# A change to a kernel

A Trainium2 kernel in Tile. Each change is traced through the code before it is run; then its result is given, and at the end why.

## The inputs

From the reference program:

~~~python
D_MODEL = 1024
BATCH = 1
SEQ = 512
DEPTH = 2
N_MIXERS = 2
N_A = (DEPTH + N_MIXERS - 1) // N_MIXERS
N_B = DEPTH // N_MIXERS
RWKV_HEAD = 64
RWKV_HEADS = D_MODEL // RWKV_HEAD
D_DECAY_LORA = max(32, int(round(1.8 * D_MODEL ** 0.5 / 32)) * 32)
D_AAA_LORA = max(32, int(round(1.8 * D_MODEL ** 0.5 / 32)) * 32)
D_MV_LORA = max(32, int(round(1.3 * D_MODEL ** 0.5 / 32)) * 32)
D_GATE_LORA = max(32, int(round(0.6 * D_MODEL ** 0.8 / 32)) * 32)
GN_EPS = RWKV_HEAD * 1e-5
ATT_HEADS = 16
ATT_HEAD_DIM = D_MODEL // ATT_HEADS
KV_LATENT = 128
IDX_HEADS = 8
IDX_DIM = 64
TOPK_MAX = 256
TOPK_DIV = 4
Q_BLOCK = 128
DSA_PROJ = ATT_HEADS * ATT_HEAD_DIM + KV_LATENT + IDX_HEADS * IDX_DIM + IDX_DIM + IDX_HEADS
REL_BUCKETS = 32
REL_MAX_DIST = 128
FFN_HIDDEN = -(-8 * D_MODEL // (3 * 256)) * 256
DEEPNORM_ALPHA = (2 * DEPTH) ** 0.25
DEEPNORM_BETA = (8 * DEPTH) ** -0.25
LN_EPS = 1e-5
DEPTH_2 = 1
HEAD_DIM = 64
N_HEADS_NSA = 8
N_KV_NSA = 2
N_HEADS_FOX = 8
def setup_inputs(seed=0):
    out = dict(first_inputs(seed))
    for name, value in second_inputs(seed + 1).items():
        if name != "x":
            out[name + "_2"] = value
    return out
def setup_inputs(seed=0):
    import zlib
    import numpy as np
    out = dict(_drawn_inputs(seed))
    spreads = {}
    factors = {'rwkv_w1': 8.0,
     'rwkv_w2': 8.0,
     'rwkv_a1': 4.354,
     'rwkv_a2': 4.32,
     'rwkv_k_k': 8.0,
     'rwkv_k_a': 6.0,
     'rwkv_lnx_g': 8.0,
     'rwkv_lnx_b': 5.192,
     'dsa_kv_norm': 6.871,
     'q_norm_nsa_2': 4.349,
     'k_norm_cmp_2': 7.334,
     'k_norm_slc_2': 7.906,
     'k_norm_win_2': 7.759,
     'cmp_pos_k_2': 8.0,
     'cmp_pos_v_2': 5.118,
     'q_norm_fox_2': 3.458,
     'k_norm_fox_2': 3.029,
     'ffn2_norm_2': 4.147,
     'ple_gate_norm_2': 26.316,
     'ple_norm_2': 10.834}
    for name, (base, spread) in spreads.items():
        noise = np.random.default_rng([zlib.crc32(name.encode()), seed]).standard_normal(out[name].shape)
        drawn = base * np.exp(spread * noise) if base else spread * noise
        out[name] = jnp.asarray(drawn.astype(out[name].dtype))
    for name, factor in factors.items():
        out[name] = (out[name] * factor).astype(out[name].dtype)
    return out
~~~

## The kernel

This version passes the check below. Parts that the changes do not touch are left out, as marked.

~~~python
from contextlib import ExitStack, contextmanager
from itertools import chain
import math
import numpy as np
import concourse.bass as bass
import concourse.tile as tile
from concourse import mybir
F32 = mybir.dt.float32
F32R = mybir.dt.float32r
BF = mybir.dt.bfloat16
AF = mybir.ActivationFunctionType
OP = mybir.AluOpType
AX = mybir.AxisListType
PSUM = bass.MemoryType.PSUM
DRAM = bass.MemoryType.DRAM
T = 512
D = 1024
NT = 4
KD = 8
FH = 2816
NH = FH // 128
EMH = math.exp(-0.5)
ALPHA = 4.0 ** 0.25
VECT = (["adab%d_%d" % (l, i) for l in range(2) for i in range(6)]
# ... lines 25 to 27 left out
ROWS = (["k_k", "k_a", "r_k", "lnx_g", "lnx_b"]
        + ["gt%d_%d" % (l, i) for l in range(2) for i in range(2)]
        + ["lng%d" % i for i in range(4)] + ["lnb%d" % i for i in range(4)] + ["plen"])
def host_consts():
    c = {}
    p = np.arange(128)
    c["ident"] = np.eye(128)
    c["cumu"] = np.where((p[:, None] // 64 == p[None, :] // 64) & (p[:, None] <= p[None, :]), -EMH, 0.0)
    s = p[:, None] % 64
    t = np.arange(64)[None, :]
    c["maska"] = np.concatenate([s < t] * 2 + [s <= t] * 2, 1)
    c["eye0"] = p[:, None] == t
    s = p[:, None] % 32
    t = np.arange(32)[None, :]
    for m in (1, 2, 4, 8, 16):
        c["lev%d" % m] = (s // (2 * m) == t // (2 * m)) & (s // m % 2 == 0) & (t // m % 2 == 1)
    c["eye32"] = s == t
    c["half"] = np.stack([p % 64 < 32, p % 64 >= 32], 1)
    t = np.arange(64)[None, :]
    s = p[:, None] % 64
    c["pair"] = (s == t) | (s == t // 32 * 32 + 31) & (t % 32 != 31)
    c["sel"] = np.broadcast_to(p[:, None] % 32 == 0, (128, 128))
    c["pcol"] = np.where(p[:, None] // 64 == np.arange(2)[None, :], -EMH, 0.0)
    c["mhalf"] = np.full((128, 8), -0.5)
    f = np.float32
    inv = f(500000.0) ** (-np.arange(0, 16, 2).astype(f) / f(16))
    ang = (np.arange(4)[None, :, None] * 128 + p[:, None, None]).astype(f) * inv
    cs, sn = np.cos(ang), np.sin(ang)
    c["cos"] = np.concatenate([cs, cs], 2).reshape(128, 64)
    c["sin"] = np.concatenate([-sn, sn], 2).reshape(128, 64)
    return c
def t5_onehot():
    f = np.float32
    n = 255 - np.arange(384)
    ok = (n >= 0) & (n < 128)
    nf = np.maximum(n, 1).astype(f)
    large = 16 + (np.log(nf / f(16)) / f(math.log(128 / 16)) * f(16)).astype(np.int32)
    b = np.where(n < 16, n, np.minimum(large, 31))
    k = np.arange(32)[:, None]
    return (((k == b) * 8.0 - (k == 31) * 8.0) * ok).astype(f)
_HC = host_consts()
CONST_OFF = {}
_o = 0
for _k, _v in _HC.items():
    CONST_OFF[_k] = (_o, _v.shape[1])
    _o += _v.shape[1]
CONST_W = _o
def pipe(gens, gap, filler=None, steps=1):
    gens = list(gens)
    live = []
    n = due = 0
    while gens or live:
        if gens and (n % gap == 0 or not live):
            live.append(gens.pop(0))
            n = 0
        n += 1
        for g in list(live):
            try:
                next(g)
            except StopIteration:
                live.remove(g)
        if filler is not None:
            due += steps
            while due >= 1:
                next(filler, None)
                due -= 1
    for _ in filler or ():
        pass
GAP = 10
STEPS = 1.6
NU = 4
MGAP = 2
MSTEPS = 1
CSTEPS = 1
FSTEPS = 2
LAG = 4
PTH = 4
PT = 3
EAT = 8
MNW = 4
PN = 8
PF = 3
AGAP = 4
TB = {"tmp": 12, "tc": 3, "ldR": 2, "ldK": 2, "ldV": 2, "ldG": 2, "th": 2, "uv": 3, "P": 6, "rn": 2, "bs": 2, "mn": 2,
      "vr": 2, "BK": 4, "bv": 5, "T1": 4, "FB": 1, "Nf": 3, "N": 2, "lev": 2, "Xt": 2, "X": 2, "Z": 3, "XF": 2}
CROWS = ("k_k", "k_a", "r_k", "lnx_b", "lnx_g")
class Net:
    def __init__(self, ctx, tc, I, out, dbg=None):
        self.ctx, self.tc, self.nc, self.I, self.out = ctx, tc, tc.nc, I, out
        self.dbg = dbg or {}
        nc = self.nc
        self.cp = ctx.enter_context(tc.tile_pool(name="cp", bufs=1))
        self.zp = ctx.enter_context(tc.tile_pool(name="zp", bufs=1))
        self.zh = self.zp.tile([128, KD, T], F32R, name="zh")
        self.zl = self.zp.tile([128, KD, T], F32R, name="zl")
        self.gp = ctx.enter_context(tc.tile_pool(name="gp", bufs=1))
        self.xp = ctx.enter_context(tc.tile_pool(name="xp", bufs=1))
        self.x = self.xroom(F32)
        self.rp = ctx.enter_context(tc.tile_pool(name="rp", bufs=1))
        self.gates = {}
        self.fins, self.live = [], []
        self.bn = {}
        self.lp = None
        self.share = self.nsplit = 0
        self.dp = ctx.enter_context(tc.tile_pool(name="dp", bufs=1, space=DRAM))
        self.xsave = self.dp.tile([128, NT, D], F32, name="xsave")
    def xroom(self, dt):
        return self.xp.tile([128, NT, D], dt, tag="x", name="x")
    def tick(self):
        for q in (self.fins, self.live):
            for g in list(q):
                if next(g, self) is self:
                    q.remove(g)
    def settle(self, left=0):
        while len(self.fins) > left:
            for _ in self.fins.pop(0):
                pass
    def finish(self):
        while self.live:
            self.tick()
    def ps(self, shape=(128, 512), dt=F32, tag="ps"):
        return self.pp.tile(list(shape), dt, tag=tag, name=tag, bufs=self.pb[tag])
    @contextmanager
    def banks(self, name, **pb):
        self.pb = pb
        with self.tc.tile_pool(name=name, bufs=8, space=PSUM) as self.pp:
            yield
    def setup(self):
        nc, I = self.nc, self.I
        self.cT = self.cp.tile([128, KD], F32, name="cT")
        nc.sync.dma_start(self.cT, I["cT"])
        self.vect = self.cp.tile([128, len(VECT), KD], F32, name="vect")
        nc.sync.dma_start(self.vect, I["vect"])
        ct = self.cp.tile([128, CONST_W], F32, name="consts")
        nc.sync.dma_start(ct, I["consts"])
        self.c = {k: ct[:, o:o + w] for k, (o, w) in CONST_OFF.items()}
        self.modT = self.cp.tile([128, 2, 6, KD], F32, name="modT")
        self.condb = self.cp.tile([128, KD, 32], F32, name="condb")
        cond = self.cp.tile([128, KD], F32, name="cond")
        nc.scalar.activation(cond, self.cT, AF.Silu)
        nc.vector.tensor_copy(self.condb, cond[:, :, None].to_broadcast([128, KD, 32]))
    def vec(self, name):
        return self.vect[:, VECT.index(name), :]
    def raw(self, src):
        n, out = src.shape[-1], []
        for h in range(0, n, 1024):
            r = self.rp.tile([128, 1024], F32, tag="raw", name="raw", bufs=4)
            self.nc.sync.dma_start(r[:, :min(n - h, 1024)], src[:, h:min(n, h + 1024)])
            out.append(r)
        return out
    def wslot(self, src, into=None):
        nc = self.nc
        n = src.shape[-1]
        out = []
        for h, r in enumerate(self.raw(src)):
            e = min(1024, n - h * 1024)
            hi, lo = into[h] if into else self.piece()
            self.split(r[:, :e], hi[:, :e], lo[:, :e])
            out.append((hi, lo))
        return out
    def piece(self):
        return tuple(self.wh.tile([128, 1024], F32R, tag=n, name=n, bufs=self.nw) for n in ("whi", "wlo"))
    def split(self, r, hi, lo):
        nc = self.nc
        nc.scalar.copy(hi, r)
        self.nsplit += 1
        if self.share and self.nsplit % self.share == 0:
            nc.gpsimd.tensor_tensor(lo, r, hi, op=OP.subtract)
        else:
            nc.vector.tensor_sub(lo, r, hi)
    def mm3(self, out, wh, wl, xh, xl, first, last):
        mm = self.nc.tensor.matmul
        mm(out, wh, xh, start=first, stop=False)
        mm(out, wh, xl, start=False, stop=False)
        mm(out, wl, xh, start=False, stop=last)
    def row(self, pool, name, eng=None, **k):
        t = pool.tile([128, D], F32, name="row_" + name, **k)
        i = ROWS.index(name)
        (eng or self.nc.gpsimd).dma_start(t, self.I["rows"][i:i + 1, :].to_broadcast([128, D]))
        return t
    def ada_chunk(self, l, ch):
# ... lines 209 to 216 left out
        row = self.gp.tile([128, 512], F32, tag="adarow", name="adarow", bufs=2)
# ... lines 218 to 235 left out
    def gate(self, l, part):
        key = (l, part)
        if key not in self.gates:
            self.gates[key] = self.row(self.gp, "gt%d_%d" % (l, part // 5), tag="gate", bufs=2)
        return self.gates[key]
    def ada(self, *chunks):
        for l, ch in chunks:
            yield from self.ada_chunk(l, ch)
    def rkv_tile(self, pool, p, q, t, w, xh, xl):
        o = self.ps((128, 256), tag="fil" if "fil" in self.pb else "ps")
        for k in range(KD):
            ws = slice((k % 4) * 256, (k % 4) * 256 + 256)
            wh, wl = w[k // 4]
            self.mm3(o, xh[:, k], xl[:, k], wh[:, ws], wl[:, ws], k == 0, k == KD - 1)
            if k % 2:
                yield
        f = pool.tile([128, 256], F32, tag="rkvo", name="rkvo", bufs=2)
        self.nc.scalar.copy(f, o)
        self.nc.sync.dma_start(self.rkv[p, q, t], f)
    def rwkv_proj(self):
        nc, tc, I = self.nc, self.tc, self.I
        self.rkv = self.dp.tile([3, 4, NT, 128, 256], F32, name="rkv")
        self.sag = self.dp.tile([3, NT, 128, 4, 256], F32, name="sag")
        self.xsd = self.dp.tile([2, 128, KD, 256], F32R, name="xsd")
        with ExitStack() as s:
            self.wh = s.enter_context(tc.tile_pool(name="wh0", bufs=1))
            self.nw, self.share = 4, 3
            pa = s.enter_context(tc.tile_pool(name="rwa", bufs=1))
            hinT = pa.tile([128, KD, T + 1], F32, name="hinT")
            xxT = pa.tile([128, KD, T], F32, name="xxT")
# ... lines 266 to 280 left out
            def modulate(ks, hf):
                for k in ks:
                    h = hinT[:, k, 1 + 256 * hf:257 + 256 * hf]
                    nc.scalar.activation(h, h, AF.Identity, scale=self.modT[:, 0, 1, k:k + 1],
                                         bias=self.modT[:, 0, 0, k:k + 1])
                    nc.vector.tensor_sub(xxT[:, k, half[hf]], hinT[:, k, 256 * hf:256 * hf + 256], h)
# ... lines 287 to 292 left out
            def mixed(p, hf, out=None):
# ... lines 294 to 298 left out
                for kq in range(2):
                    f = pa.tile([128, 4, 256], F32, name="xsf", bufs=2)
# ... lines 301 to 304 left out
                    if out == "dram":
                        hi, lo = (pa.tile([128, 4, 256], F32R, name=n, bufs=1) for n in ("xsh", "xsl"))
# ... lines 307 to 314 left out
            hwt = pa.tile([128, T], F32, name="hw")
            hw, hg2 = hwt[:65, :], hwt[96:, :]
            ha = pa.tile([65, T], F32, name="ha")
            hg = pa.tile([128, T], F32, name="hg")
            nc.gpsimd.memset(hwt, 1.0)
            nc.gpsimd.memset(ha, 1.0)
            w2t = pa.tile([128, D], F32, name="w2")
            w2, g2b = w2t[:65, :], w2t[96:, :]
            a2 = pa.tile([65, D], F32, name="a2")
            g2 = pa.tile([128, D], F32, name="g2")
# ... lines 325 to 340 left out
            for hf in range(2):
# ... lines 342 to 353 left out
                for t in (2 * hf, 2 * hf + 1):
                    tk = slice(t * 128, (t + 1) * 128)
                    for i, prods in enumerate((((hw, w2),), ((ha, a2),), ((hg, g2), (hg2, g2b)))):
                        for n in range(2):
# ... lines 358 to 361 left out
                            f = pa.tile([128, 512], F32, name="sago", bufs=2)
                            nc.scalar.activation(f, o, AF.Sigmoid if i < 2 else AF.Copy)
                            nc.sync.dma_start(self.sag[i, t, :, 2 * n:2 * n + 2], f.rearrange("p (q j) -> p q j", q=2))
            def tiles(p, q, hf, w, xs):
                for t in range(2):
                    tk = slice(t * 128, (t + 1) * 128)
                    for _ in self.rkv_tile(pa, p, q, 2 * hf + t, w, xs[0][:, :, tk], xs[1][:, :, tk]):
                        pass
# ... lines 370 to 389 left out
        nc, I = self.nc, self.I
# ... lines 391 to 412 left out
    def ple_proj(self, pool, w):
        nc, I = self.nc, self.I
        self.pes = self.dp.tile([4, NT, 128, 256], F32, name="pes")
        self.pss = self.cp.tile([128, NT, 4], F32, name="pss")
        self.wslot(I["ple_wp"], w)
        yield
        for t in range(NT):
            if t % 2 == 0:
                p, = self.raw(I["pT"])
                p = p.rearrange("p (k t) -> p k t", k=2)[:, :, t * 128:t * 128 + 256]
                ph, pl = (pool.tile([128, 2, 256], F32R, name=n, bufs=1) for n in ("ph", "pl"))
# ... lines 424 to 426 left out
            for q in range(4):
# ... lines 428 to 432 left out
                f = pool.tile([128, 256], F32, tag="rkvo", name="pe", bufs=2)
# ... lines 434 to 436 left out
    def rwkv(self):
        nc, tc, I = self.nc, self.tc, self.I
        with ExitStack() as s:
            pe = s.enter_context(tc.tile_pool(name="rwe", bufs=1))
            rows = [pe.tile([128, D], F32, name=n) for n in CROWS]
            with self.banks("pp1", ps=6, acc=2):
                self.rwkv_proj()
            with self.banks("pp2", ps=5, acc=2, fil=1):
                self.rwkv_core(s, s.enter_context(tc.tile_pool(name="rwc", bufs=1)), rows)
    def rwkv_core(self, s, pl, rows):
        nc, tc, I, c = self.nc, self.tc, self.I, self.c
        mm = nc.tensor.matmul
        kkb, kab, rkb, lbb, lgb = rows
        u = s.enter_context(tc.tile_pool(name="rwu", bufs=4))
        W = 256
        def tmp(n="tmp"):
            return u.tile([128, W], F32, tag=n, name=n, bufs=TB[n])
        def hv(t):
            return t.rearrange("p (h j) -> p h j", h=4)
        def bc(ap, n=64):
            return ap[:, :, None].to_broadcast([ap.shape[0], ap.shape[1], n])
        h2 = (slice(0, 64), slice(64, 128))
        quads = [slice(32 * g, 32 * g + 32) for g in range(4)]
        SV = [pl.tile([128, 2, 4, 64], F32, name="SV%d" % i) for i in range(4)]
        U0 = [[pl.tile([128, 4, 64], F32, name="U0_%d%d" % (i, k)) for k in range(2)] for i in range(2)]
        T2 = [pl.tile([128, 4, 2, 64], F32, name="T2_%d" % i) for i in range(NU)]
# ... lines 463 to 472 left out
        def ut(shape, name, tag=None):
            return u.tile(list(shape), F32, tag=tag or name, name=name, bufs=TB[tag or name])
        def unit(tt, hq):
# ... lines 476 to 485 left out
            R, K, V = [ut([128, W], n) for n in ("ldR", "ldK", "ldV")]
# ... lines 487 to 511 left out
            P = ut([64, 4, 2], "P")
# ... lines 513 to 538 left out
            BK = ut([128, 2, W], "BK")
# ... lines 540 to 553 left out
            FB = ut([64, 4, 2, 128], "FB")
# ... lines 555 to 589 left out
            N = ut([128, 4, 32], "N")
# ... lines 591 to 593 left out
            def blk(name):
                return ut([128, 4, 32], name)
            def level(m):
                n = blk("lev")
                nc.gpsimd.tensor_tensor(n, N, c["lev%d" % m][:, None, :].to_broadcast([128, 4, 32]), op=OP.mult)
                return n
# ... lines 600 to 604 left out
            for m in (2, 4, 8, 16):
# ... lines 606 to 611 left out
                Z = blk("Z")
# ... lines 613 to 626 left out
            XF = ut([128, 4, 64], "XF")
# ... lines 628 to 680 left out
            G = ut([128, W], "ldG")
# ... lines 682 to 718 left out
    def weights(self, name, nw=6):
        self.nw = nw
        return self.tc.tile_pool(name=name, bufs=1)
    def rest(self, upto):
        nc, tc, I, ctx = self.nc, self.tc, self.I, self.ctx
        with self.weights("wh1") as self.wh, ExitStack() as st:
            with self.banks("pp3", ps=6, acc=2):
                with tc.tile_pool(name="ep0", bufs=1) as self.lp:
# ... lines 727 to 739 left out
            with self.banks("pp5", ps=6, acc=2):
                with tc.tile_pool(name="ep1", bufs=1) as self.lp:
# ... lines 742 to 755 left out
        with self.banks("pp8", ps=6, acc=2), self.weights("wh3") as self.wh, tc.tile_pool(name="ep3", bufs=1) as self.lp:
# ... lines 757 to 759 left out
    def dump(self, name, upto, at):
        if upto == at and name in self.dbg:
            self.nc.sync.dma_start(self.dbg[name], self.x)
    def ln_fold(self, l, i):
        nc = self.nc
        part = (4, 3) if i == 0 else (1, 0)
        m = l if i == 0 else l + 1
        sc, sh = (self.modT[:, m, p, :] for p in part)
        A = self.xp.tile([128, KD], F32, tag="foldA", name="foldA", bufs=2)
        B = self.xp.tile([128, KD], F32, tag="foldB", name="foldB", bufs=2)
        n = 2 * l + i
        nc.vector.tensor_mul(A, self.vec("lng%d" % n), sc)
        nc.vector.tensor_mul(B, self.vec("lnb%d" % n), sc)
        nc.vector.tensor_add(B, B, sh)
        return A, B
# ... lines 775 to 793 left out
    def tz(self, name):
        if name == "zf":
            return self.gp.tile([128, 512], F32, tag="adarow", name=name, bufs=2)
        if self.lp is None:
            return self.gp.tile([128, D], F32, tag="gate", name=name, bufs=2)
        return self.lp.tile([128, D], F32, tag=name, name=name, bufs=2)
    def stats(self, t, h, y):
        if h == 0:
            self.bn[t] = self.lp.tile([128, 2, 6], F32, tag="bnst", name="bnst", bufs=5)
        self.nc.vector.bn_stats(self.bn[t][:, h, :], self.x[:, t, h * 512:(h + 1) * 512])
    def moments(self, t, eps):
        mv = self.lp.tile([128, 2], F32, tag="bnmv", name="bnmv", bufs=2)
        self.nc.vector.bn_aggr(mv, self.bn[t])
        rs = self.lp.tile([128, 2], F32, tag="bnrs", name="bnrs", bufs=2)
        self.nc.vector.tensor_scalar_add(rs[:, 0:1], mv[:, 1:2], eps)
        self.nc.gpsimd.tensor_tensor(rs[:, 0:1], rs[:, 0:1], self.c["mhalf"][:, 0:1], op=OP.pow)
        self.nc.vector.tensor_scalar_mul(rs[:, 1:2], mv[:, 0:1], -1.0)
        return rs
# ... lines 812 to 815 left out
        def half(t, h, y):
            s = slice(h * 512, (h + 1) * 512)
            nc.vector.tensor_mul(y, y, gt[:, s])
            x = self.x[:, t, s]
            nc.vector.scalar_tensor_tensor(x, x, ALPHA, y, op0=OP.mult, op1=OP.add)
        def fin(t):
            if not rows:
                rows.extend(self.row(self.lp, nm % n, tag="lnrow", bufs=2) for nm in ("lng%d", "lnb%d"))
            x = self.x[:, t, :]
            rs = self.moments(t, 1e-5)
            nc.vector.tensor_mul(rs[:, 1:2], rs[:, 1:2], rs[:, 0:1])
            nc.scalar.activation(x[:, :512], x[:, :512], AF.Identity, scale=rs[:, 0:1], bias=rs[:, 1:2])
            nc.vector.tensor_scalar(x[:, 512:], x[:, 512:], rs[:, 0:1], rs[:, 1:2], op0=OP.mult, op1=OP.add)
            yield
            self.to_zT(t, x, A, B)
            yield
        def affine():
            for t in range(NT):
                x = self.x[:, t, :]
                for h, eng in ((0, nc.vector), (1, nc.vector)):
                    s = slice(h * 512, (h + 1) * 512)
                    eng.tensor_tensor(x[:, s], x[:, s], rows[0][:, s], op=OP.mult)
                    eng.tensor_tensor(x[:, s], x[:, s], rows[1][:, s], op=OP.add)
                if i == 0:
                    nc.sync.dma_start(self.xsave[:, t, :], x)
# ... lines 841 to 862 left out
    def ffn(self, wgu, wd, ends, after=None):
# ... lines 864 to 890 left out
        def gate_up(js):
# ... lines 892 to 904 left out
            for j in js:
                pg, pu = ps[j]
                h = self.fp.tile([128, T], F32, tag="hid", name="hid", bufs=2)
# ... lines 908 to 910 left out
        def keep(j, h):
            hh = self.fp.tile([128, T], F32R, tag="hidh", name="hidh", bufs=5)
            hl = self.fp.tile([128, T], F32R, tag="hidl", name="hidl", bufs=5)
            nc.scalar.copy(hh, h)
            nc.vector.tensor_sub(hl, h, hh)
            hid[j] = (hh, hl)
        zs = [self.fp.tile([128, 4, 4, 256], F32R, name=n) for n in ("zsh", "zsl")]
# ... lines 918 to 935 left out
        def gate_up7(j, tail):
# ... lines 937 to 952 left out
            def prod(o, p, h, z, first):
                for k in range(4):
                    s = slice(h * 512 + k * 128, h * 512 + k * 128 + 128)
                    for i, (x, y) in enumerate(((p[0], z[0]), (p[0], z[1]), (p[1], z[0]))):
                        nc.tensor.matmul(o, x[:, s], y[k], start=first and k + i == 0, stop=k + i == 5,
                                         skip_group_check=not first)
            h, g = (self.fp.tile([128, 2, 256], F32, tag=n, name=n, bufs=2) for n in ("hid", "hid2"))
# ... lines 960 to 972 left out
            def rest():
                prod(u, p1, 0, zt(1), False)
                nc.scalar.copy(g[:, 1], u)
                yield
                prod(u, p3, 0, zt(2), False)
                nc.scalar.activation(h, h, AF.Silu)
                nc.vector.tensor_add(g[:, 1], g[:, 1], g[:, 0])
                nc.vector.tensor_mul(h[:, 0], h[:, 0], u)
                nc.vector.tensor_mul(h[:, 1], h[:, 1], g[:, 1])
                keep(j, h.rearrange("p i t -> p (i t)"))
# ... lines 983 to 986 left out
        for _ in sums():
# ... lines 988 to 996 left out
        for _ in tail:
            pass
        down(len(groups) - 1)
    def block_ffn(self, l, fin, after):
        nc = self.nc
        with self.tc.tile_pool(name="fp", bufs=1) as self.fp:
            gt = self.gate(l, 5)
            def first(t, h, y):
                if t == 0 and h == 0:
                    self.x = self.xroom(F32)
                nc.scalar.copy(self.x[:, t, h * 512:(h + 1) * 512], y)
            def mid(t, h, y):
                a = self.x[:, t, h * 512:(h + 1) * 512]
                nc.vector.tensor_add(a, a, y)
            def before(t):
                x = self.tz("zn")
                nc.sync.dma_start(x, self.xsave[:, t, :])
                for h in range(2):
                    s = slice(h * 512, (h + 1) * 512)
                    a = self.x[:, t, s]
                    nc.vector.tensor_mul(a, a, gt[:, s])
                    nc.vector.scalar_tensor_tensor(a, x[:, s], ALPHA, a, op0=OP.mult, op1=OP.add)
            def last(t, h, y):
                s = slice(h * 512, (h + 1) * 512)
                a = self.x[:, t, s]
                nc.vector.tensor_mul(y, y, gt[:, s])
                nc.vector.tensor_add(a, a, y)
            self.ffn(self.I["gu%d" % l], self.I["wd%d" % l], (first, mid, last, before, fin), after)
    def add_x(self, t, h, y, scale=1.0):
        x = self.x[:, t, h * 512:(h + 1) * 512]
        self.nc.vector.scalar_tensor_tensor(x, y, scale, x, op0=OP.mult, op1=OP.add)
    def half_ffn(self, i, fin):
        def end(t, h, y):
            self.add_x(t, h, y, 0.5)
        with self.tc.tile_pool(name="fp", bufs=1) as self.fp:
            self.ffn(self.I["gu2_%d" % i], self.I["wd2_%d" % i], (end, end, end, lambda t: None, fin))
    def rstd(self, ss, n, eps=1e-6):
        nc = self.nc
        nc.vector.tensor_scalar(ss, ss, 1.0 / n, eps, op0=OP.mult, op1=OP.add)
        nc.gpsimd.tensor_tensor(ss, ss, self.c["mhalf"][:, :1].to_broadcast([128, ss.shape[1]]), op=OP.pow)
    def rms(self, name):
        nc = self.nc
        sums = {}
        def part(t, h, room):
            if h == 0:
                sums[t] = self.xp.tile([128, 2], F32, tag="rmss", name="rmss", bufs=5)
            nc.scalar.activation(room, self.x[:, t, h * 512:(h + 1) * 512], AF.Square, accum_out=sums[t][:, h:h + 1])
        def fin(t):
            zn, ss = self.tz("zn"), sums[t]
            x, rs = self.x[:, t, :], ss[:, 0:1]
            nc.vector.tensor_add(rs, rs, ss[:, 1:2])
            self.rstd(rs, D)
            for h in range(2):
                s = slice(h * 512, (h + 1) * 512)
                nc.scalar.activation(zn[:, s], x[:, s], AF.Copy, scale=rs)
            yield
            yield
            self.to_zT(t, zn, self.vec(name))
# ... lines 1055 to 1060 left out
        def fin(t):
            if not rows:
                rows.extend(self.row(self.lp, nm, tag="lnrow", bufs=2) for nm in ("lng3", "lnb3"))
            rs = self.moments(t, 1e-5)
            room = self.tz("zn")
            for h in range(2):
                s = slice(h * 512, (h + 1) * 512)
                x = self.x[:, t, s]
                nc.vector.scalar_tensor_tensor(x, x, rs[:, 1:2], rows[0][:, s], op0=OP.add, op1=OP.mult)
                nc.vector.scalar_tensor_tensor(x, x, rs[:, 0:1], rows[1][:, s], op0=OP.mult, op1=OP.add)
                then.part(t, h, room[:, s])
            yield from then(t)
        fin.part = self.stats
        return fin
    def mixer(self):
        nc, tc, I, c = self.nc, self.tc, self.I, self.c
        with ExitStack() as st:
            m = st.enter_context(tc.tile_pool(name="mp", bufs=1))
            self.qa = m.tile([128, 8, T], F32R, name="qa")
            self.kn = [m.tile([128, 2, 2, T], F32R, name="kn%d" % b) for b in range(2)]
            self.vn = [m.tile([128, NT, 128], F32, name="vn%d" % b) for b in range(2)]
            self.qf, self.kf = (m.tile([128, 4, T], F32, name=n) for n in ("qf", "kf"))
            self.vf = m.tile([128, NT, 512], F32, name="vf")
            self.mp = m
            self.tok = [m.tile([128, 16, 2, 32], F32, tag="tok", name="tok", bufs=2) for b in range(2)]
            self.kc = m.tile([128, 2, 2, 32], F32R, name="kc")
            self.vc = m.tile([128, 2, 4, 64], F32, name="vc")
            nc.gpsimd.memset(self.vc, 0.0)
            self.ga = m.tile([128, NT, 24], F32, name="ga")
            self.lf = m.tile([128, NT, 2, 32], F32, name="lf")
            self.gain = m.tile([128, 6, 64], F32, name="gain")
            nc.gpsimd.dma_start(self.gain, I["hgain"][None].to_broadcast([128, 6, 64]))
            self.gcol = m.tile([128, 2], F32, name="gcol")
# ... lines 1094 to 1098 left out
            with self.weights("wh2", MNW) as self.wh, tc.tile_pool(name="mt", bufs=1) as self.mt:
                self.mix_proj(filler)
            self.mix_att(filler)
    def heads(self, x, y, n, gain=None):
        nc, mt = self.nc, self.mt
        hv = lambda a: a.rearrange("p (h j) -> p h j", h=n)
        sq = self.gp.tile([128, n * 64], F32, tag="adarow", name="hsq", bufs=2)
        ss = mt.tile([128, n], F32, tag="hss", name="hss", bufs=3)
        nc.scalar.activation(sq, x, AF.Square)
        nc.vector.reduce_sum(ss, hv(sq), axis=AX.X)
        self.rstd(ss, 64)
        nc.vector.tensor_mul(hv(y), hv(x), ss[:, :, None].to_broadcast([128, n, 64]))
        if gain is not None:
            nc.gpsimd.tensor_tensor(hv(y), hv(y), self.gain[:, gain:gain + 1, :].to_broadcast([128, n, 64]), op=OP.mult)
    def rope(self, y, n, t):
        nc, mt = self.nc, self.mt
        x = y.rearrange("p (h j) -> p h j", h=n)
        a, b = (mt.tile([128, n, 16], F32, tag="rp%d%d" % (n, i), name="rp", bufs=2) for i in range(2))
        cs, sn = (self.c[k][:, None, t * 16:t * 16 + 16] for k in ("cos", "sin"))
        g = (nc.vector if n == 2 else nc.gpsimd).tensor_tensor
        g(a, x[:, :, :16], cs.to_broadcast([128, n, 16]), op=OP.mult)
        g(b[:, :, :8], x[:, :, 8:16], sn[:, :, :8].to_broadcast([128, n, 8]), op=OP.mult)
        g(b[:, :, 8:], x[:, :, :8], sn[:, :, 8:].to_broadcast([128, n, 8]), op=OP.mult)
        g(x[:, :, :16], a, b, op=OP.add)
    def mix_proj(self, filler):
        nc, I, c, mt = self.nc, self.I, self.c, self.mt
# ... lines 1125 to 1137 left out
        def flip(src, n, tag="ps"):
            pt = self.ps((128, n, 128), tag=tag)
            for i in range(n):
                nc.tensor.transpose(pt[:, i, :], src[:, i * 128:(i + 1) * 128], c["ident"])
            return pt
        def keys(b, x, t, tk):
            k = mt.tile([128, 128], F32, name="kst", bufs=2)
            self.heads(x, k, 2, 2 + b)
            self.rope(k, 2, t)
            kd = mt.tile([128, 2, 2, 64], F32, name="kd", bufs=2)
            nc.vector.tensor_copy(kd, k.rearrange("p (g j) -> p g j", g=2)[:, :, None, :].to_broadcast([128, 2, 2, 64]))
            yield
            yield
            pt = flip(kd.rearrange("p g e j -> p (g e j)"), 2)
            nc.scalar.copy(self.kn[b][:, 0, :, tk], pt)
            nc.vector.tensor_sub(self.kn[b][:, 1, :, tk], pt, self.kn[b][:, 0, :, tk])
        toks = [self.ps(tag="acc") for _ in range(2)]
        def kv(t, o, tk):
            y = mt.tile([128, 256], F32, name="kvt", bufs=2)
# ... lines 1157 to 1173 left out
        def qn(t, o, tk):
            y = mt.tile([128, 512], F32, name="qt", bufs=3)
            self.heads(o, y, 8, 0)
            self.rope(y, 8, t)
            yield
            yield
            yield
            pt = flip(y, 4)
            for e in range(2):
                hs, ls = slice(64 * e, 64 * e + 64), slice(64 - 64 * e, 128 - 64 * e)
                nc.scalar.copy(self.qa[hs, e::2, tk], pt[hs])
                nc.vector.tensor_sub(self.qa[ls, e::2, tk], pt[hs], self.qa[hs, e::2, tk])
        def kw(t, o, tk):
# ... lines 1187 to 1195 left out
            a = mt.tile([128, NT, 8], F32, name="fa")
# ... lines 1197 to 1209 left out
    def fox_proj(self):
        nc, I, c = self.nc, self.I, self.c
# ... lines 1212 to 1214 left out
        def flip(y, dst, tk, i):
            pt = self.ps((128, 2, 128), tag="fil")
            for k in range(2):
                nc.tensor.transpose(pt[:, k, :], y[:, k * 128:(k + 1) * 128], c["ident"])
            nc.scalar.activation(dst[:, :, tk], pt, AF.Copy, scale=self.gcol[:, i:i + 1])
            yield
        sets = [(q, p) for q in range(2) for p in range(3)]
        def split(r, g):
            self.split(r[g], *ws[g])
# ... lines 1224 to 1228 left out
        for (q, p), after in zip(sets, sets[1:] + [None]):
            for t in range(NT):
# ... lines 1231 to 1247 left out
                else:
                    y = self.gp.tile([128, 256], F32, tag="gate", name="qt", bufs=2)
# ... lines 1250 to 1257 left out
        nc, I, c = self.nc, self.I, self.c
# ... lines 1259 to 1313 left out
    def mix_att(self, filler):
        nc, tc, I, c = self.nc, self.tc, self.I, self.c
        mm = nc.tensor.matmul
        with ExitStack() as st:
            w = st.enter_context(tc.tile_pool(name="ma", bufs=1))
            on, of = (w.tile([128, NT, T], F32, name=n) for n in ("on", "of"))
            idb = w.tile([128, 128], BF, name="idb2")
            nc.vector.tensor_copy(idb, c["ident"])
            mb = w.tile([128, 128], BF, name="mb")
# ... lines 1323 to 1325 left out
            mc = w.tile([128, NT, 32], F32, name="mcm")
# ... lines 1327 to 1329 left out
            cs = w.tile([128, T], F32R, name="cs")
            hs8 = w.tile([128, 8], F32R, name="hs8")
            def sums():
                tri = w.tile([128, T], F32, tag="pn", name="tri", bufs=PN)
# ... lines 1334 to 1344 left out
                cl = w.tile([128, T], F32R, tag="pn", name="cl", bufs=PN)
# ... lines 1346 to 1349 left out
            def soft(o, n, p, sm):
                mx = w.tile([128, 1], F32, tag="mx", name="mx", bufs=4)
                nc.vector.reduce_max(mx, o[:, :n], axis=AX.X)
                nc.vector.tensor_scalar_mul(mx, mx, -0.125)
                nc.scalar.activation(p[:, :n], o[:, :n], AF.Exp, scale=0.125, bias=mx, accum_out=sm)
            def flip(t, ps):
                k = NT // (t + 1)
                for i in range(0, len(ps), k):
                    pt = self.ps((128, k, t + 1, 128))
                    for e, p in enumerate(ps[i:i + k]):
                        for j in range(t + 1):
                            nc.tensor.transpose(pt[:, e, j, :], p[:, j * 128:(j + 1) * 128], c["ident"])
                    n = min(k, len(ps) - i)
                    th = w.tile([128, k, t + 1, 128], F32, tag="pT", name="pT", bufs=PT)
                    turn[0] += 1
                    (nc.vector.tensor_copy if turn[0] % 2 == 0 else nc.scalar.copy)(th[:, :n], pt[:, :n])
                    yield [th[:, e] for e in range(n)]
            def logits(t, *parts):
                n = (t + 1) * 128
                o = self.ps()
                for i, (q, k) in enumerate(parts):
                    mm(o[:, :n], q, k[:, :n], start=(i == 0), stop=(i == len(parts) - 1))
                    if i == 0:
                        mm(o[:, n - 128:n], idb, mb, start=False, stop=False)
                return o
            compressed, turn = set(), [0]
            count = {(k, t): 0 for k in (0, 4) for t in range(NT)}
            def cmp(t):
                tk = slice(t * 128, (t + 1) * 128)
                pc = w.tile([128, 8, 32], F32, tag="pc", name="pc", bufs=2)
# ... lines 1380 to 1387 left out
                mx = w.tile([128, 8], F32, tag="mxc", name="mxc", bufs=2)
# ... lines 1389 to 1392 left out
                sm = w.tile([128, 8], F32, tag="smc", name="smc", bufs=2)
# ... lines 1394 to 1401 left out
                pct = self.mp.tile([128, 2, 128], F32, tag="tok", name="pct", bufs=2)
# ... lines 1403 to 1413 left out
            def gate(t):
                return self.ga[:, t, :].rearrange("p (h b) -> p h b", b=3)
            def nsa(t, i):
# ... lines 1417 to 1420 left out
                sm = w.tile([128, 2, 2], F32, tag="sm", name="sm", bufs=4)
                for b in range(2):
                    for e in range(2):
# ... lines 1424 to 1426 left out
                        p = w.tile([128, T], F32, tag="pn", name="pn", bufs=PN)
# ... lines 1428 to 1452 left out
            def fox(t, i):
# ... lines 1454 to 1458 left out
                sm = w.tile([128, 2], F32, tag="smf", name="smf", bufs=4)
                for e in range(2):
# ... lines 1461 to 1463 left out
                    p = w.tile([128, T], F32, tag="pf", name="pf", bufs=PF)
# ... lines 1465 to 1482 left out
            def norm(t, y, k0):
# ... lines 1484 to 1488 left out
                sq = w.tile([128, T], F32, tag="pn", name="nsq", bufs=PN)
                rs = w.tile([128, 1], F32, tag="nrs", name="nrs", bufs=2)
# ... lines 1491 to 1511 left out
    def ple(self):
        nc, I = self.nc, self.I
        with self.tc.tile_pool(name="ple", bufs=1) as p:
            row = self.row(p, "plen")
            rs = p.tile([128, NT], F32, name="ers")
            nc.vector.reduce_sum(rs, self.pss, axis=AX.X)
            self.rstd(rs, D)
            ee = [p.tile([128, D], F32, name="ee%d" % t) for t in range(NT)]
# ... lines 1520 to 1523 left out
            def half(t, n, y):
                s = slice(n * 512, (n + 1) * 512)
                g = p.tile([128, 512], F32, name="pg", bufs=3)
                nc.scalar.activation(g, y, AF.Sigmoid)
                nc.vector.tensor_mul(g, g, ee[t][:, s])
                nc.vector.tensor_add(g, g, self.x[:, t, s])
                nc.sync.dma_start(self.out[0, t * 128:(t + 1) * 128, s], g)
            self.out_proj(I["ple_wg"], (half, None))
    def proj_tiles(self, ws):
        os = [self.ps() for _ in ws]
        part = len(ws) > 1
        for ci, c in enumerate((slice(0, 256), slice(256, 512)) if part else (slice(0, 512),)):
            if part:
                self.settle(2 - 2 * ci)
            for o, w in zip(os, ws):
                for k in range(KD):
                    s = slice(k * 128, (k + 1) * 128)
                    self.mm3(o[:, c], w[0][:, s], w[1][:, s], self.zh[:, k, c], self.zl[:, k, c], k == 0, k == KD - 1)
                self.tick()
        return os
    def dsa_bias(self):
        nc = self.nc
        self.toep = self.dp.tile([16, 128, 384], F32, name="toep")
        with self.tc.tile_pool(name="tb", bufs=1) as p:
            rb = p.tile([32, 16], F32, name="rb")
            oh = p.tile([32, 384], F32, name="oh")
# ... lines 1550 to 1553 left out
            r = p.tile([16, 384], F32, name="toer")
            nc.scalar.copy(r, o[:16, :384])
            nc.gpsimd.dma_start(self.toep, r[:, None, :].to_broadcast([16, 128, 384]))
    def dsa_proj(self, st, outs):
        nc, tc, I, c = self.nc, self.tc, self.I, self.c
        pa = st.enter_context(tc.tile_pool(name="dsa", bufs=1))
        o = self.op = {}
        def new(name, shape, dt=F32):
            o[name] = pa.tile(list(shape), dt, name=name)
            return o[name]
# ... lines 1564 to 1566 left out
        qT, kt = new("qT", [128, 8, T]), new("kt", [128, NT, 128])
        kfh, kfl = new("kfh", [128, T], F32R), new("kfl", [128, T], F32R)
        o["masks"] = [pa.tile([128, (t + 1) * 128], BF, name="mask%d" % t) for t in range(NT)]
        idb, kidx = new("idb", [128, 128], BF), new("kidx", [128, T])
        wi, qi = new("wi", [128, NT, 8]), new("qi", [128, 4, T])
        masks = o["masks"]
        o["ready"] = [0]
        op, mm = o, nc.tensor.matmul
        def index():
            for t in range(1, NT):
                n = (t + 1) * 128
                w = pa.tile([128, T], F32, tag="work", name="work", bufs=1)[:, :n]
                for h in range(8):
                    hs = slice(64 * (h % 2), 64 * (h % 2) + 64)
                    o = self.ps()
                    mm(o[:, :n], qi[hs, h // 2, t * 128:n], kidx[hs, :n], start=True, stop=True)
                    rl = o
                    nc.scalar.activation(rl[:, :n], o[:, :n], AF.Relu)
                    if h == 0:
                        nc.vector.tensor_scalar(w, rl[:, :n], wi[:, t, h:h + 1], 0.0, op0=OP.mult, op1=OP.add)
                    else:
                        nc.vector.scalar_tensor_tensor(w, rl[:, :n], wi[:, t, h:h + 1], w, op0=OP.mult, op1=OP.add)
                    yield
                d = w[:, n - 128:]
                nc.gpsimd.affine_select(d, d, pattern=[[-1, 128]], compare_op=OP.is_ge, fill=-1e30,
                                        base=0, channel_multiplier=1)
                yield
                for r in range(16):
                    m8 = pa.tile([128, 8], F32, tag="m8", name="m8", bufs=2)
                    nc.vector.max(m8, w)
                    nc.vector.match_replace(w, m8, w, -3e38)
                    if r % 2:
                        yield
                nc.vector.tensor_scalar(masks[t], w, -2.9e38, -1e30, op0=OP.is_gt, op1=OP.mult)
                op["ready"][0] = t
                yield
        nc.gpsimd.memset(masks[0], 0.0)
        nc.gpsimd.affine_select(masks[0], masks[0], pattern=[[-1, 128]], compare_op=OP.is_ge, fill=-1e30,
                                base=0, channel_multiplier=1)
        o["index"] = index()
        with tc.tile_pool(name="idx", bufs=1) as pi:
            nkv = pi.tile([128, 128], F32, name="nkv")
            nc.gpsimd.dma_start(nkv, I["kv_norm"].to_broadcast([128, 128]))
            kv = pi.tile([128, T], F32, name="kv")
            nc.scalar.copy(kv, outs[0])
            nc.vector.tensor_copy(kidx[:64], outs[1][:64])
            nc.scalar.copy(kidx[64:], outs[1][:64])
            wT = pi.tile([128, T], F32, name="wT")
            nc.vector.tensor_copy(wT[64:72], outs[1][64:72])
            for j in range(4):
                (nc.vector.tensor_copy if j % 2 else nc.scalar.copy)(qi[:, j, :], outs[2 + j])
            nc.vector.tensor_copy(idb, c["ident"])
            def latent():
                pt = self.ps((128, NT, 128), tag="acc")
                for t in range(NT):
                    nc.tensor.transpose(pt[:, t, :], kv[:, t * 128:(t + 1) * 128], c["ident"])
                sq = pi.tile([128, 128], F32, name="ksq", bufs=2)
                ss = pi.tile([128, NT], F32, name="kss")
                for t in range(NT):
                    nc.scalar.activation(sq, pt[:, t, :], AF.Square, accum_out=ss[:, t:t + 1])
                self.rstd(ss, 128)
                yield
                for t in range(NT):
                    nc.vector.scalar_tensor_tensor(kt[:, t, :], pt[:, t, :], ss[:, t:t + 1], nkv,
                                                   op0=OP.mult, op1=OP.mult)
                pw = self.ps((128, NT, 8), tag="acc")
                for t in range(NT):
                    nc.tensor.transpose(pw[:, t, :], wT[64:72, t * 128:(t + 1) * 128], c["ident"][64:72, 64:72])
                nc.vector.tensor_scalar_mul(wi, pw, 8 ** -0.5 * 64 ** -0.5)
                yield
                yield
                pt = self.ps(tag="acc")
                for t in range(NT):
                    nc.tensor.transpose(pt[:, t * 128:(t + 1) * 128], kt[:, t, :], c["ident"])
                nc.scalar.copy(kfh, pt)
                nc.vector.tensor_sub(kfl, pt, kfh)
            self.live.append(latent())
            for j in range(4):
                for i, w in enumerate(self.wslot(I["dsa_w"][3 + j])):
                    (nc.vector.tensor_copy if i else nc.scalar.copy)(qT[:, 2 * j + i, :], self.proj_tiles([w])[0])
                    for _ in range(2 if j > 0 else 0):
                        next(o["index"])
            self.finish()
    def dsa_att(self, st):
        nc, tc, I, c, o_ = self.nc, self.tc, self.I, self.c, self.op
        mm = nc.tensor.matmul
        wuk, wuv, qT, kt, kfh, kfl, masks, idb, ready = (
            o_[n] for n in ("wuk", "wuv", "qT", "kt", "kfh", "kfl", "masks", "idb", "ready"))
        pb = st.enter_context(tc.tile_pool(name="att", bufs=1))
        f = lambda x: x.rearrange("p h t -> p (h t)")
        def attend(t, g):
            while ready[0] < t:
                next(filler, None)
            n = (t + 1) * 128
            tk = slice(t * 128, (t + 1) * 128)
            nb = min(n, 256)
            bias = pb.tile([128, 4, 256], F32, name="bias", bufs=3)
            a = self.toep[:]
            nc.sync.dma_start(bias[:, :, 256 - nb:],
                              bass.AP(tensor=a.tensor, offset=a.offset + g * 4 * 128 * 384 + 127 + 256 - nb,
                                      ap=[[383, 128], [128 * 384, 4], [1, nb]]))
            l2 = self.wh.tile([128, 2, 4, 128], F32R, tag="whi", name="lat", bufs=self.nw)
            lh, ll = l2[:, 0], l2[:, 1]
            for e in range(2):
                pl = self.ps((128, 2, 128))
                hs = slice(64 * e, 64 * e + 64)
                for i in range(2):
                    mm(pl[:, i, :], wuk[hs, 2 * g + i, :], qT[hs, 2 * g + i, tk], start=True, stop=True)
                nc.scalar.copy(lh[:, e::2], pl)
                nc.vector.tensor_sub(ll[:, e::2], pl, lh[:, e::2])
            yield
            mx = pb.tile([128, 4], F32, name="mx", bufs=3)
            m0 = pb.tile([128, 4], F32, name="m0", bufs=3) if n > 256 else None
            sm = pb.tile([128, 4], F32, name="sm", bufs=3)
            ps = []
            for i in range(4):
                o = self.ps()
                mm(o[:, :n], lh[:, i, :], kfh[:, :n], start=True, stop=False)
                mm(o[:, :n], lh[:, i, :], kfl[:, :n], start=False, stop=False)
                mm(o[:, :n], ll[:, i, :], kfh[:, :n], start=False, stop=False)
                mm(o[:, :n], idb, masks[t], start=False, stop=True)
                yield
                start = -3e38
                if n > 256:
                    start = m0[:, i:i + 1]
                    nc.vector.reduce_max(start, o[:, :n - 256], axis=AX.X)
                nc.vector.tensor_tensor_reduce(out=o[:, n - nb:n], in0=o[:, n - nb:n], in1=bias[:, i, 256 - nb:],
                                               scale=1.0, scalar=start, op0=OP.add, op1=OP.max,
                                               accum_out=mx[:, i:i + 1])
                nc.vector.tensor_scalar_mul(mx[:, i:i + 1], mx[:, i:i + 1], -0.125)
                if i % 2 == 0:
                    pair = self.wh.tile([128, 2, T], F32, tag="wlo", name="p", bufs=self.nw)
                p = pair[:, i % 2]
                nc.scalar.activation(p[:, :n], o[:, :n], AF.Exp, scale=0.125, bias=mx[:, i:i + 1],
                                     accum_out=sm[:, i:i + 1])
                ps.append(p)
                yield
            po = self.ps(tag="acc")
            for j in range(t + 1):
                pt = self.ps((128, 4, 128))
                for i in range(4):
                    nc.tensor.transpose(pt[:, i, :], ps[i][:, j * 128:(j + 1) * 128], c["ident"])
                th = pb.tile([128, 4, 128], F32, name="pth", bufs=PTH)
                (nc.vector.tensor_copy if t == 3 and j % 2 else nc.scalar.copy)(th, pt)
                yield
                mm(po, kt[:, j, :], f(th), start=(j == 0), stop=(j == t))
                yield
            ol = pb.tile([128, 4, 128], F32, name="ol", bufs=2)
            nc.scalar.copy(f(ol), po)
            yield
            po = self.ps((128, 4, 64))
            for i in range(4):
                mm(po[:, i, :], ol[:, i, :], wuv[:, 4 * g + i, :], start=True, stop=True)
            nc.vector.reciprocal(sm, sm)
            zt = pb.tile([128, 4, 64], F32, name="zt", bufs=2)
            nc.vector.tensor_mul(zt, po, sm[:, :, None].to_broadcast([128, 4, 64]))
            yield
            pz = self.ps((128, 2, 128))
            for i in range(2):
                nc.tensor.transpose(pz[:, i, :], zt[:, 2 * i:2 * i + 2].rearrange("p h j -> p (h j)"), c["ident"])
            zs = (slice(None), slice(2 * g, 2 * g + 2), tk)
# ... lines 1728 to 1730 left out
        filler = chain(o_["index"], self.ada((1, 4), (1, 5), (1, 10), (1, 11)))
        pipe([attend(t, g) for t in range(NT) for g in range(4)], AGAP, filler)
def body(ctx, tc, I, out, dbg=None, upto=99):
    n = Net(ctx, tc, I, out, dbg)
    n.setup()
    n.rwkv()
    n.rest(upto)
def layout(inp):
    g = {k: np.asarray(v) for k, v in inp.items()}
    A = {}
# ... lines 1741 to 1795 left out
    ps = [cols(1, 2, 3, 4), cols(0), cols(5, 6, 7, 11)]
    ps[2] = np.concatenate([ps[2], np.zeros((D, 224), np.float32)], 1)
# ... lines 1798 to 1803 left out
    A["gcol"] = cc(np.stack([np.tile(g[n][0], 2) for n in ("q_norm_fox_2", "k_norm_fox_2")], 1))
# ... lines 1805 to 1820 left out
def kernel(**inputs):
    import concourse.bacc as bacc
    from concourse.bass_utils import run_bass_kernel_spmd
    arrays = layout(inputs)
    nc = bacc.Bacc("TRN2", target_bir_lowering=False, num_devices=1)
    I = {k: nc.dram_tensor("in_" + k, a.shape, F32, kind="ExternalInput").ap() for k, a in arrays.items()}
    out = nc.dram_tensor("out", (1, T, D), F32, kind="ExternalOutput").ap()
    with tile.TileContext(nc) as tc, ExitStack() as ctx:
        body(ctx, tc, I, out)
    r = run_bass_kernel_spmd(nc, [{"in_" + k: a for k, a in arrays.items()}], core_ids=[0])
    return r.results[0]["out"]
~~~

## The check

Each version is built for the chip and then run in the instruction-level simulator with its race detector on. The run must end, and the outputs must be finite and agree with the reference within bounds. A version can fail by a data race, a semaphore race, a deadlock, NaN or inf, wrong values, a read of memory that it has not written, or a refusal by the build. The simulator fills memory that was never written with NaN and refuses most reads of bytes that still belong to an earlier tile. Tile gives a tile its slot at its first write; tiles of one tag take their slots in the order in which the code first writes them, while other ready work may be reordered; a deadlock over slots is found when the kernel is built.

## Change 1, to the kernel above

~~~diff
--- before.py
+++ after.py
@@ -107,7 +107,7 @@
 MNW = 4
 PN = 8
 PF = 3
-AGAP = 4
+AGAP = 2
 TB = {"tmp": 12, "tc": 3, "ldR": 2, "ldK": 2, "ldV": 2, "ldG": 2, "th": 2, "uv": 3, "P": 6, "rn": 2, "bs": 2, "mn": 2,
       "vr": 2, "BK": 4, "bv": 5, "T1": 4, "FB": 1, "Nf": 3, "N": 2, "lev": 2, "Xt": 2, "X": 2, "Z": 3, "XF": 2}
 CROWS = ("k_k", "k_a", "r_k", "lnx_b", "lnx_g")
@@ -1644,7 +1644,7 @@
             for j in range(4):
                 for i, w in enumerate(self.wslot(I["dsa_w"][3 + j])):
                     (nc.vector.tensor_copy if i else nc.scalar.copy)(qT[:, 2 * j + i, :], self.proj_tiles([w])[0])
-                    for _ in range(2 if j > 0 else 0):
+                    for _ in range(3 if j > 1 else 0):
                         next(o["index"])
             self.finish()
     def dsa_att(self, st):
~~~

### Trace

1. The diff, hunk by hunk.
 - `AGAP = 4` becomes 2. It is the `gap` of `pipe([attend(t, g) ...], AGAP, filler)`, so it changes the interleaving of the sixteen `attend` generators. It touches `bias`, `mx`, `m0`, `sm` (bufs 3), `lat` on `whi`, pairs on `wlo`, `pth`, `ol`, `zt`, and PSUM tags `ps` and `acc`.
 - In `dsa_proj`, `2 if j > 0` becomes `3 if j > 1`, which moves draws of `o["index"]`.

2. Second hunk: is anything read before it is written? With two pieces per slot, draws were 3·2·2 = 12 and are now 2·2·3 = 12. `index` reads `wi`, which `latent` writes in its second step. `proj_tiles([w])` ticks once per call, so the two calls of j = 0 reach `nc.vector.tensor_scalar_mul(wi, pw, ...)`. The first draw now comes later still. `kidx`, `qi` and `masks[0]` are written above the loop. `ready` is a build-time counter, and `attend` draws the filler until it suffices. This hunk is harmless.

3. `pipe` with gap 2: the first pass appends attend 0 and sets n to 1; the next makes n 2; the third appends attend 1 and resets n. Attend k therefore starts in pass 2k, and its step #s runs in pass 2k+s-1, oldest first.

4. Steps of `attend` at t = 0:
 - #1: `lat` and two `pl`.
 - #2, #4, #6, #8: matmuls into o0 to o3.
 - #3, #5, #7, #9: their reduce and `Exp`.
 - #10: `pt` and `th`; #11: `po`; #12: `ol`.
 - #13: `po = self.ps((128, 4, 64))`, `reciprocal(sm, sm)`, `zt`.
 - #14: `pz`.

 Each further t adds two steps per j.

5. `lat` spans #1 to #8. At gap 2 that is about four live tiles against the default `nw=6`; closed by `def weights(self, name, nw=6)`.

6. `bias` has 3 slots and is held from #1 to #9. Attend 3's load (pass 6) waits for attend 0's last `tensor_tensor_reduce` (pass 8). Attend 0's o3 is issued in pass 7 ahead of attend 3's o0, so it gets a bank first. That is delay only.

7. `sm` has 3 slots. Its first write is the `accum_out=sm[:, i:i + 1]` of the first `Exp`, at #3; its last read is the `zt` multiply at #13. Attend 3's first `Exp` is in pass 6+2 = 8 and needs the slot of attend 0, 1 or 2. Attend 0 frees first, in pass 12. Attends 1 and 2 free in passes 14 and 16. So attend 3's `Exp` must wait for work that the code issues later. Is that only a delay, as scheduling may reorder ready work?

8. It depends on what attend 0 still needs: the `ps` tile of #13. Slots of one tag go in the code's order of first write, so every earlier `o` claims a bank first. Each `o` has shape (128, 512) fp32, which is 2 KiB per partition, one bank; the Trainium skill's PSUM page gives a bank exactly that size. The tag has six, from `banks(..., ps=6, acc=2)`; `rest` is partly left out, but both printed openings in its first weights block say so, and eight banks are all there are.

9. `o` tiles that cannot be released, because their `Exp` needs `sm` of attend 3 or of a later one in the same queue:
 - pass 7: o0 of attend 3;
 - pass 9: o1 of attend 3, o0 of attend 4;
 - pass 11: o2 of attend 3, o1 of attend 4, o0 of attend 5.

 That is six. Their matmuls need only `lat`, `kfh`, `kfl`, `idb` and masks, so nothing stops them taking banks. Earlier `pl`, `pt` and o tiles of attends 0 to 2 drain through copies and their own `Exp`.

10. In pass 12 attend 0 asks for its `po` of (128, 4, 64): seventh, with all six banks held. Its `zt` cannot run, so `sm` of attend 0 is never freed, so attend 3's `Exp` never runs, so no bank is freed. Attends 1 and 2 want the same tile later in the order. The cycle closes. Filler tiles on `ps` could only add claims.

11. Does the same count condemn gap 4? At t = 0, attend 3's first `Exp` is in pass 14 and attend 0's `zt` in pass 12: no wait. At t = 3, `Exp` is at 4k+14 and `zt` at 4k+18; blocked tiles by then are o0, o1, o2 of attend k+3 and o0 of k+4, four of six. So gap 4 drains, consistent with the passing version.

12. The `wlo` pairs also overrun six slots at t = 3 with gap 2, but the cycle of step 10 is met earlier, at t = 0. No race is added, since Tile still orders the conflicting accesses that it sees.

13. Weighing: the index hunk is clean; the spacing creates a slot cycle between `sm` and `ps` that the fixed order within each tag makes certain. The forecast is a deadlock over slots, found at build.

Verdict before the run: it deadlocks (chance of passing: 4 in 100).

### Result

The version deadlocked.

~~~text
DeadlockException: Deadlock detected!
Tile sm_14199 (needed by I-14222, InstActivation from kernel.py::1700) is waiting for a slot of tag 'sm' (without tag= or offset=, a tile's tag is its name) of pool 'att' (bufs=3); all of that tag's slots are held by sm_14057, sm_14098, sm_14147.
Tile ps_14321 (needed by I-14322, InstMatmult from kernel.py::1684) is waiting for a slot of tag 'ps' (without tag= or offset=, a tile's tag is its name) of pool 'pp4' (bufs=5); all of that tag's slots are held by ps_14200, ps_14253, ps_14258, ps_14265, ps_14316.
Tile bias_14365 (needed by I-14366, InstDMACopy from kernel.py::1665) is waiting for a slot of tag 'bias' (without tag= or offset=, a tile's tag is its name) of pool 'att' (bufs=3); all of that tag's slots are held by bias_14165, bias_14223, bias_14289.
Tile raw_15884 (needed by I-15885, InstDMACopy from kernel.py::175) is waiting for a slot of tag 'raw' (without tag= or offset=, a tile's tag is its name) of pool 'rp' (bufs=4); all of that tag's slots are held by raw_15744, raw_15746, raw_15756, raw_15758.
If the tiles on a line above must be live at the same time, raise bufs= for their tag or give some of them another tag.
  line 1828, in kernel: with tile.TileContext(nc) as tc, ExitStack() as ctx:
~~~

## Trying a fix

Steps 7 to 10 found it: sm_14199, needed by the Exp at line 1700, waits behind three held sm; pool pp4 has 5 ps banks, not six. Besides more sm slots, step 12's pairs need wider spacing than 2, so AGAP itself is partly the fault; 3 stays tighter than 4.

~~~diff
--- before.py
+++ after.py
@@ -108,5 +108,5 @@
 PN = 8
 PF = 3
-AGAP = 2
+AGAP = 3
 TB = {"tmp": 12, "tc": 3, "ldR": 2, "ldK": 2, "ldV": 2, "ldG": 2, "th": 2, "uv": 3, "P": 6, "rn": 2, "bs": 2, "mn": 2,
       "vr": 2, "BK": 4, "bv": 5, "T1": 4, "FB": 1, "Nf": 3, "N": 2, "lev": 2, "Xt": 2, "X": 2, "Z": 3, "XF": 2}
@@ -1678,5 +1678,5 @@
             mx = pb.tile([128, 4], F32, name="mx", bufs=3)
             m0 = pb.tile([128, 4], F32, name="m0", bufs=3) if n > 256 else None
-            sm = pb.tile([128, 4], F32, name="sm", bufs=3)
+            sm = pb.tile([128, 4], F32, name="sm", bufs=6)
             ps = []
             for i in range(4):
~~~

At gap 3 and t = 3, sm lives from pass 3k+2 to 3k+18, and attend k+6 first writes it at 3k+20, so six slots suffice. Bias frees one pass before reuse. The wlo pairs still wait, holding about three or four ps banks of five while attend k finishes its transposes. Left-out ada_chunk claims are the main risk; three more sm tiles cost under 100 bytes per partition. Chance of passing: 80 in 100.

The patched version passed the check.

The run confirms that `AGAP = 3` with six `sm` slots cures the fault for the check; the patched version was not run on a chip. Half of the tightening from 4 to 2 is given up. "need wider spacing than 2" is unproven: no run kept gap 2 with more `sm` slots, and neither edit was run alone. If the pairs bind there, the `wlo` slots are the other place. `ada_chunk` claims were a guess at left-out lines.

## Why change 1 failed

The deciding rule, that slots of one tag go in the order of first write, is the check's. It lets blocked logits tiles keep their banks ahead of the `ps` tile that `zt` needs. Gap 4 was protected although `sm` had three slots: at most three logits tiles are stuck on `sm` before the `zt` that frees a slot, which leaves two banks of five.

On a chip. The build stops while the instructions are being ordered, so no program exists and nothing reaches a chip.

The trace in hindsight. The forecast was right. Step 7 decided it.

Step 8, "The tag has six", is false: pool `pp4` shows `bufs=5`; it rested on left-out lines. Step 9, "o tiles of attends 0 to 2 drain", is likely false: the ids put o2 and o3 of attend 2 among the held. Step 10, "seventh, with all six banks held", is false: the build stopped with a sixth tile wanted against five, likely in pass 11. Step 11's "four of six" is false: the tag has five banks, and at t = 3 only k = 12 has an attend k+3 and there is no attend 16, so it is three of five.

Step 12's `wlo` overrun at t = 3 recounts to at most 6 + 4 = 10 live against six, as in pass 32, without filler pieces; no such wait was reported. With gap 3 the count is at most 4 + 3 = 7, first in pass 36, so the patched version can still wait there, and it passed.

To carry over. When the spacing of interleaved generators shrinks, compare, for a tag of which each generator takes one tile, the pass of its first write `bufs` generators later with the pass of the earliest holder's last read. A late slot alone is only a delay; it deadlocks when that read itself needs something held or claimed first by the work that waits, so count the PSUM tiles that get stuck ahead of it. Take the slot count from the pool actually open, not from a neighbouring one.
